# A change to a kernel

A Trainium2 kernel in raw Bass. Each change is traced through the code before it is run; then its result is given, and at the end why.

## The inputs

From the reference program:

~~~python
D_MODEL = 1024
BATCH = 1
SEQ = 512
DEPTH = 2
N_MEM = 256
HEAD_DIM = 64
N_MEM_HEADS = 4
MEM_WIDTH = N_MEM_HEADS * HEAD_DIM
CONV_WIDTH = D_MODEL - MEM_WIDTH
CONV_K = 3
N_Q_HEADS = CONV_WIDTH // HEAD_DIM
N_KV_HEADS = 4
GROUP = N_Q_HEADS // N_KV_HEADS
Q_WIDTH = N_Q_HEADS * HEAD_DIM
KV_WIDTH = N_KV_HEADS * HEAD_DIM
A_PROJ = 3 * CONV_WIDTH + MEM_WIDTH
B_PROJ = Q_WIDTH + MEM_WIDTH
WINDOW = 128
BLOCK = 128
REL_BUCKETS = 32
REL_MAX_DIST = 128
D_FF = ((8 * D_MODEL + 3 * 256 - 1) // (3 * 256)) * 256
N_A = DEPTH // 2
N_B = DEPTH - N_A
EPS = 1e-5
DEPTH_2 = 1
NSA_HEADS = 8
NSA_KV_GROUPS = 2
NSA_HEAD_DIM = 64
NSA_WIDTH = NSA_HEADS * NSA_HEAD_DIM
NSA_KV_WIDTH = NSA_KV_GROUPS * NSA_HEAD_DIM
CMP_LEN = 32
CMP_STRIDE = 16
CMP_HIDDEN = 256
SEL_BLOCK = 64
SEL_TOPN = 16
WINDOW_2 = 512
Q_BLOCK = 128
ROPE_THETA = 500000.0
ROPE_DIM = NSA_HEAD_DIM // 4
RET_HEADS = 4
RET_QK_DIM = 128
RET_V_DIM = 256
RET_QK_WIDTH = RET_HEADS * RET_QK_DIM
RET_CHUNK = 128
def setup_inputs(seed=0):
    out = dict(first_inputs(seed))
    for name, value in second_inputs(seed + 1).items():
        if name != "x":
            out[name + "_2"] = value
    return out
def setup_inputs(seed=0):
    import zlib
    import numpy as np
    out = dict(_drawn_inputs(seed))
    spreads = {}
    factors = {'kv_norm': 4.045,
     'b_sinks': 6.336,
     'mem_norm': 7.334,
     'b_nsa_gate_2': 8.0,
     'cmp_pe_k_2': 64.0,
     'cmp_pe_v_2': 8.0}
    for name, (base, spread) in spreads.items():
        noise = np.random.default_rng([zlib.crc32(name.encode()), seed]).standard_normal(out[name].shape)
        drawn = base * np.exp(spread * noise) if base else spread * noise
        out[name] = __import__('jax').numpy.asarray(drawn.astype(out[name].dtype))
    for name, factor in factors.items():
        out[name] = (out[name] * factor).astype(out[name].dtype)
    return out
~~~

## The kernel

This version passes the check below. Parts that the changes do not touch are left out, as marked.

~~~python
import math
import concourse.bass as bass
import numpy as np
from concourse import mybir
F32 = mybir.dt.float32
R32 = mybir.dt.float32r
BF16 = mybir.dt.bfloat16
ACT = mybir.ActivationFunctionType
ALU = mybir.AluOpType
AX = mybir.AxisListType
P = 128
S = 512
D = 1024
KT = D // P
NMEM = 256
HD = 64
# ... lines 17 to 19 left out
TB = S // P
# ... lines 21 to 26 left out
MASKED = -1.0e30
# ... lines 28 to 43 left out
N_SECOND = 176
N_GATE = 186
N_RET = 187
N_ZN = 203
# ... lines 48 to 53 left out
V_MIX0, V_MEM, V_FFN0, V_MIX1, V_FFN1, V_LAST, V_PRE, V_POST = range(8)
SQUARES = 9
LAST_DVE = 6
NCMP = 31
CLEN = 32
CSTRIDE = 16
GH = 4
RH = 4
RDV = 256
EMPTY = -1.0e29
TINY = float(np.finfo(np.float32).tiny)
def out_index(n):
    return n if n <= N_DOWN0 else n - 8 if n <= N_DOWN1 else n - 16
def build(nc, a, out):
    base = (nc.sbuf_base + 31) // 32 * 32
    top = [base]
    def at(name, shape, dtype, offset):
        return nc.alloc_sbuf_tensor_at(name, shape, dtype, offset=offset)
    def sb(name, shape, dtype=F32):
        size = int(np.prod(shape[1:])) * (2 if dtype == BF16 else 4)
        t = at(name, shape, dtype, top[0])
        top[0] += (size + 31) // 32 * 32
        return t
# ... lines 77 to 89 left out
    mv1 = sb("mv1", [P, 2, NMEM])
    ident = sb("ident", [P, P])
    ones = sb("ones", [P, P])
    gains = sb("gains", [P, 9, KT])
    conv_w = sb("conv_w", [P, CT, 3])
    sinks = sb("sinks", [P, 12])
    half = sb("half", [P, TB])
    acc2 = sb("acc2", [P, S])
# ... lines 98 to 113 stand in the diff
    rs = sb("rs", [P, TB])
    nmx = sb("nmx", [P, 2, TB])
    den = sb("den", [P, 2, TB])
    sq = at("sq", [P, 2, S], F32, tmp_at)
    sq2 = at("sq2", [P, 2, S], F32, tmp_at + 4096)
    g0 = top[0]
    K1 = 1024
# ... lines 121 to 156 left out
    qn = at("qn", [P, GH, S], F32, g0)
    ks = at("ks", [P, S], F32, g0 + 8 * K1)
    kw = at("kw", [P, S], F32, g0 + 10 * K1)
    windows = [at(f"windows{i}", [P, CLEN // 2, 2 * NCMP], F32, g0 + (12 + 8 * i) * K1) for i in range(2)]
    p_n = at("p_n", [P, 2, GH, S], F32, g0 + 12 * K1)
    rope_n = at("rope_n", [P, 2, S], F32, g0 + 28 * K1)
    rot_r = at("rot_r", [P, 2, S], F32, g0 + 28 * K1)
    vs = at("vs", [P, TB, P], F32, g0 + 32 * K1)
    vw = at("vw", [P, TB, P], F32, g0 + 34 * K1)
    rope_r = at("rope_r", [P, 2, S], F32, g0 + 36 * K1)
# ... lines 167 to 173 stand in the diff
    qr = at("qr", [P, RH, S], F32, g0 + 56 * K1)
    kr = at("kr", [P, RH, S], F32, g0 + 64 * K1)
    vr = at("vr", [P, TB, RH * RDV], F32, g0 + 72 * K1)
    ya_hi = at("ya_hi", [P, GH, S], R32, g0)
    ya_lo = at("ya_lo", [P, GH, S], R32, g0 + 8 * K1)
    decay = at("decay", [P, RH, S], F32, g0 + 16 * K1)
    att = at("att", [P, TB, S], F32, g0 + 24 * K1)
    on = at("on", [P, TB, RDV], F32, g0 + 32 * K1)
# ... lines 182 to 184 left out
    yb_lo = at("yb_lo", [P, KT, S], R32, g0 + 72 * K1)
    mg_hi = at("mg_hi", [P, KT, S], R32, g0)
    mg_lo = at("mg_lo", [P, KT, S], R32, g0 + 32 * K1)
# ... lines 188 to 194 stand in the diff
    raw_in = [sem(f"raw_in{i}") for i in range(RAW)]
    x_in = [sem(f"x_in{i}") for i in range(4)]
# ... lines 197 to 206 left out
    lin_read = sem("lin_read")
# ... lines 208 to 216 left out
    rstd_ready = sem("rstd_ready")
# ... lines 218 to 269 left out
    w1k_in = sem("w1k_in")
    w1v_in = sem("w1v_in")
# ... lines 272 to 275 left out
    turn_mm = sem("turn_mm")
    turn_ready = sem("turn_ready")
# ... lines 278 to 284 stand in the diff
    gate_mm = sem("gate_mm")
    gate_ready = sem("gate_ready")
    cm_scores = sem("cm_scores")
    cm_step = sem("cm_step")
    cm_exp = sem("cm_exp")
    cm_probs = sem("cm_probs")
# ... lines 291 to 302 left out
    oa_ready = sem("oa_ready")
# ... lines 304 to 325 left out
    scratch = nc.dram_tensor("rel_scratch", (12, P, NREL), F32, kind="Internal").ap()
# ... lines 327 to 337 left out
    NS = 16
    NS_FIRST, RT_FIRST = N_RET, N_ZN + 2
# ... lines 340 to 389 left out
    with nc.Block() as block:
        @block.sync
        def _(sp):
# ... lines 393 to 403 left out
            sp.dma_start(ident[:], a["ident"]).then_inc(const_in, 16)
# ... lines 405 to 425 left out
            for n in range(N_SECOND, N_GATE):
                if n == N_SECOND + RAW:
                    sp.wait_ge(lin_read, out_index(N_SECOND))
                    sp.dma_start(w1[:, 0], a["cmp_w1"][0]).then_inc(w1k_in, 16)
                if n == N_SECOND + RAW + 2:
                    sp.dma_start(w1[:, 1], a["cmp_w1"][1]).then_inc(w1v_in, 16)
# ... lines 432 to 449 left out
                sp.dma_start(out[:, k, :], x[:, k, :]).then_inc(out_done, 16)
            sp.wait_ge(out_done, 16 * KT)
# ... lines 452 to 457 stand in the diff
                pool.memset(acc[:], 0.0).then_inc(acc_ready, 1)
                pool.wait_ge(acc_ready, SQUARES * v + 1)
            def squares(v, cols=S):
                clear(v)
                for k in range(KT):
                    pool.wait_ge(sq_ready, KT * v + k + 1)
                    pool.wait_ge(acc_ready, SQUARES * v + 1 + k)
                    pool.tensor_tensor(acc[:, 0:cols], acc[:, 0:cols], sq[:, k % 2, 0:cols],
                                       ALU.add).then_inc(acc_ready, 1)
# ... lines 467 to 501 left out
            for k in range(KT):
                pool.wait_ge(sq_ready, KT * V_LAST + k + 1)
                pool.wait_ge(acc_ready, SQUARES * V_LAST + 1 + k)
                pool.tensor_tensor(acc[:], acc[:], sq[:, k % 2, :], ALU.add).then_inc(acc_ready, 1)
                pool.wait_ge(sq2_ready, k + 1)
                pool.wait_ge(acc2_ready, k + 1)
                pool.tensor_tensor(acc2[:], acc2[:], sq2[:, k % 2, :], ALU.add).then_inc(acc2_ready, 1)
            power(V_LAST)
            pool.wait_ge(norm_var, V_PRE + 1)
            pool.tensor_tensor(rs2[:], var[:], half[:], ALU.pow).then_inc(norm_pow, 1)
            for i, n in enumerate(m for t in range(N_SECOND, N_END) for m in handled(t) if m in ROPE):
                kind, dst = ROPE[n]
                pool.wait_ge(rope_in, 16 * 2)
                pool.wait_ge(lin_read, out_index(n) + 1)
# ... lines 516 to 520 left out
                pool.tensor_tensor(dst, dst, turned, ALU.add).then_inc(rope_ready, 1)
# ... lines 522 to 526 left out
            pool.wait_ge(rstd_ready, V_POST + 1)
            pool.wait_ge(x1_ready, KT)
            for k in range(LAST_DVE, KT):
                pool.tensor_tensor(yg[:, k, :], yg[:, k, :], rstd[:], ALU.mult).then_inc(fin_gain2, 1)
                pool.wait_ge(fin_gain2, k - LAST_DVE + 1)
                pool.tensor_tensor(x[:, k, :], x[:, k, :], yg[:, k, :], ALU.add).then_inc(out_part2, 1)
        @block.scalar
        def _(act):
# ... lines 535 to 556 left out
            def spread(v, dst, cols=S):
                act.wait_ge(norm_spread, v + 1)
                act.activation(dst, ps[:, stat_bank, 0:cols], ACT.Copy).then_inc(rstd_ready, 1)
            def residual(k, q, v, g, slot, first=False):
                act.wait_ge(lin_read, q + 1)
# ... lines 562 to 692 left out
            act.wait_ge(lin_read, out_index(N_QM1))
            act.wait_ge(table_out, 16)
            rows = bass.AP(tensor=scratch.tensor, offset=scratch.offset + P - 1,
                           ap=[[NREL - 1, P], [P * NREL, 12], [1, 256]])
            act.dma_start(bias[:], rows).then_inc(bias_in, 16)
# ... lines 698 to 747 left out
            act.wait_ge(lin_read, out_index(N_SECOND))
            act.dma_start(rope_n[:], a["rope"][0]).then_inc(rope_in, 16)
            act.dma_start(rope_r[:], a["rope"][1]).then_inc(rope_in, 16)
            def ns_exps(u):
                b, g, br, keys = ns_unit(u)
                act.wait_ge(ns_max, u + 1)
                if u >= 2:
                    act.wait_ge(ns_turned, GH * (u - 1))
# ... lines 756 to 759 left out
            def ns_normalise(u):
                keys = ns_unit(u)[3]
                act.wait_ge(ns_den, 2 * u + 2)
                act.wait_ge(ns_exp, GH * u + GH)
# ... lines 764 to 766 left out
            def ns_evac(u, js):
# ... lines 768 to 770 left out
                for j in js:
                    act.wait_ge(ns_turned, GH * u + j + 1)
# ... lines 773 to 775 left out
            def ns_out(u):
                b, g, br, keys = ns_unit(u)
                if g and br:
                    act.wait_ge(ns_pv, u + 1)
                    act.activation(oa[:, :, b * P:(b + 1) * P],
                                   ps[:, 1, :].rearrange("p (j t) -> p j t", j=GH), ACT.Copy)\
                        .then_inc(oa_ready, 1)
# ... lines 783 to 785 left out
            def gate_strip(n, func):
                e = gated_index(n)
                act.wait_ge(lin_read, out_index(n) + 1)
# ... lines 789 to 819 left out
            for n in range(N_SECOND, N_END):
# ... lines 821 to 833 left out
                if NS_FIRST < n <= NS_FIRST + NS:
                    ns_evac(n - 1 - NS_FIRST, (2, 3))
                if n == NS_FIRST + NS:
                    ns_out(NS - 1)
                if n == N_SECOND + 3:
# ... lines 839 to 851 stand in the diff
                    act.activation(tmp[0:24, 2, :], tmp[0:24, 2, :], ACT.Sigmoid, bias=gate_b[:])\
# ... lines 853 to 862 stand in the diff
                    act.wait_ge(ns_turned, GH * NS)
                    act.dma_start(decay[:], a["decay"]).then_inc(decay_in, 16)
# ... lines 865 to 869 left out
        def _(dve):
# ... lines 871 to 881 left out
            def variance(v, eps, tiles=TB):
                dve.wait_ge(norm_sum, v + 1)
                dve.tensor_scalar(var[:, 0:tiles], ps[:, stat_bank, 0:tiles], 1.0 / D, eps,
                                  ALU.mult, ALU.add).then_inc(norm_var, 1)
# ... lines 886 to 891 left out
            def scaled(n, bank, dst, factor=None):
# ... lines 893 to 897 left out
                ins.then_inc(lin_read, 1)
            def memory_scaled(n, bank, dst):
                dve.wait_ge(blk_done, n + 1)
                dve.tensor_tensor(dst, ps[:, bank, 0:NMEM], rmem[:], ALU.mult).then_inc(lin_read, 1)
            def residual(k, n, bank):
                dve.wait_ge(blk_done, n + 1)
                dve.tensor_tensor(x[:, k, :], x[:, k, :], ps[:, bank, :], ALU.add).then_inc(lin_read, 1)
            def mem_maxima(layer, i):
                u = 4 * layer + i
                dve.wait_ge(mem_scores, u + 1)
                dve.tensor_reduce(nmx[:, u % 2, :], ps[:, 2:4, :].rearrange("p k (b m) -> p (k b) m", b=2),
                                  AX.X, ALU.max, negate=True).then_inc(mem_max, 1)
            def mem_normalise(layer, i):
                u, pm = 4 * layer + i, (pm0, pm1)[layer]
                dve.wait_ge(mem_exp, 4 * u + 4)
                dve.reciprocal(den[:, u % 2, :], den[:, u % 2, :]).then_inc(mem_rden, 1)
# ... lines 914 to 949 left out
            def l0_epilogue(n):
                bank = bank_of(n)
# ... lines 952 to 968 left out
                elif what == 1:
                    scaled(n, bank, v_s[:])
                    dve.wait_ge(lin_read, n + 1)
                    dve.tensor_tensor(v_s[:], v_s[:], u_s[:], ALU.mult).then_inc(conv_step, 1)
# ... lines 973 to 975 left out
                    for back in (1, 2):
                        dve.wait_ge(conv_step, 5 * i + 1 + back)
                        dve.scalar_tensor_tensor(y_s[:, back:S], v_s[:, 0:S - back],
                                                 conv_w[:, i, 2 - back:3 - back], y_s[:, back:S],
                                                 ALU.mult, ALU.add).then_inc(conv_step, 1)
                else:
                    scaled(n, bank, u_s[:])
                    dve.wait_ge(lin_read, n + 1)
                    dve.tensor_tensor(y_s[:], y_s[:], u_s[:], ALU.mult).then_inc(conv_step, 1)
# ... lines 985 to 992 left out
            for n in range(N_QM0, N_OUT0 + 1):
                if n in (1, 2, 3, 4, 5, 9):
                    split(n + 1, KT * P)
                if n == 4:
                    dve.wait_ge(rstd_ready, 1)
                    for m in range(3):
                        l0_epilogue(m)
                if n == 9:
                    dve.wait_ge(rstd_ready, 2)
# ... lines 1002 to 1028 left out
            def ffn(layer, n0, v, q0):
                def body(i, first=False, last=False):
                    for j in range(2):
# ... lines 1032 to 1045 left out
                        dve.tensor_tensor(tmp[:, 2 * j + 1, :], tmp[:, 2 * j, :], tmp[:, 2 * j + 1, :],
                                          ALU.mult).then_inc(gu_ready, 1)
# ... lines 1048 to 1082 left out
            def sw_maxima(u):
# ... lines 1084 to 1098 left out
                dve.tensor_reduce(nmx[:, u % 2, 0:GROUP], s_sw[:, u % 2, :, 0:1 + keys], AX.X, ALU.max,
                                  negate=True).then_inc(sw_max, 1)
            def sw_normalise(u):
                keys = sw_unit(u)[3]
                dve.wait_ge(sw_exp, GROUP * (u + 1))
                dve.reciprocal(den[:, u % 2, 0:GROUP], den[:, u % 2, 0:GROUP]).then_inc(sw_den, 1)
                dve.wait_ge(sw_den, u + 1)
                some = GROUP - 1
                dve.tensor_tensor(p_sw[:, u % 2, 0:some, 1:1 + keys], p_sw[:, u % 2, 0:some, 1:1 + keys],
                                  den[:, u % 2, 0:some].unsqueeze(2).to_broadcast([P, some, keys]),
                                  ALU.mult).then_inc(sw_probs, 1)
# ... lines 1110 to 1134 left out
            for n in range(N_QM1, N_OUT1 + 1):
                if n == N_QM1 + 2:
                    diagonal(V_MIX1)
                    split(n + 1, KT * P)
                    dve.wait_ge(rstd_ready, V_MIX1 + 1)
# ... lines 1140 to 1162 left out
            def rotate(n):
                kind, i = ROPE[n][0], turned_before(n)[0]
                dve.wait_ge(rope_in, 16 * 2)
                if kind:
                    dve.wait_ge(lin_read, out_index(n) + 1)
# ... lines 1168 to 1171 left out
                    dve.tensor_tensor(dst[HD:P], src[0:HD], sin[0:HD], ALU.mult).then_inc(rope_sin, 1)
# ... lines 1173 to 1175 left out
                dve.tensor_tensor(strip_of(n), ps[:, turn_bank(n), :], (rope_n, rope_r)[kind][:, 1, :],
                                  ALU.mult).then_inc(rope_sin, 1)
# ... lines 1178 to 1181 left out
            def windows_of(i):
                if i == 0:
                    dve.wait_ge(rope_ready, 1)
                else:
                    dve.wait_ge(lin_read, out_index(N_SECOND + 1) + 1)
                dve.wait_ge(small2_in, 16 * 5)
                for g in range(2):
                    for odd in range(2):
                        of, to = slice(HD * g, HD * g + HD), slice(HD * odd, HD * odd + HD)
                        src = (kcr, vcr)[i][of].rearrange("p (c l o) -> p l c o", l=CSTRIDE // 2, o=2)
                        for w in range(2):
                            ls = slice(CSTRIDE // 2 * w, CSTRIDE // 2 * (w + 1))
                            place = pe2[of, i, odd, ls].unsqueeze(2).to_broadcast([HD, CSTRIDE // 2, NCMP])
# ... lines 1195 to 1223 stand in the diff
                dve.tensor_reduce(nmx[:, u % 2, :], ps[:, 2:6, 0:keys], AX.X, ALU.max, negate=True)\
                    .then_inc(ns_max, 1)
            def ns_normalise(u):
                b, g, br, keys = ns_unit(u)
                dve.wait_ge(ns_exp, GH * u + GH)
                dve.reciprocal(den[:, u % 2, :], den[:, u % 2, :]).then_inc(ns_den, 1)
                dve.wait_ge(ns_den, 2 * u + 1)
                dve.wait_ge(gate_ready, 1)
                dve.tensor_tensor(den[:, u % 2, :], den[:, u % 2, :],
                                  gate_n[:, b, 12 * g + 1 + br:12 * g + 12:3], ALU.mult).then_inc(ns_den, 1)
# ... lines 1234 to 1237 left out
            def ns_evac(u):
# ... lines 1239 to 1241 left out
                dve.wait_ge(ns_turned, GH * u + 1)
                dve.tensor_copy(pT_n[:, 0:b + 1, 0:P], ps[:, 6, 0:keys].rearrange("p (c t) -> p c t", t=P))\
                    .then_inc(ns_pTd, 1)
            def cmp_evac(u):
                if ns_unit(u)[2]:
                    dve.wait_ge(cm_turned, u // 2 + 1)
                    dve.tensor_copy(pT_c[:], ps[0:NCMP, 6, :]).then_inc(cm_pT, 1)
# ... lines 1249 to 1270 left out
            def ret_norm(h):
# ... lines 1272 to 1274 left out
                for ic in range(TB):
                    dve.tensor_scalar(on[:, ic, :], ret_bank(ic), bn2[:, h % 2, ic, 0:1],
                                      bn2[:, h % 2, ic, 1:2], ALU.subtract, ALU.mult).then_inc(rt_norm, 1)
# ... lines 1278 to 1283 left out
            def epilogue(n):
                bank, q = bank_of(n), out_index(n)
# ... lines 1286 to 1289 left out
                elif n == N_GATE:
                    dve.wait_ge(blk_done, n + 1)
                    dve.tensor_tensor(tmp[0:24, 2, :], ps[0:24, bank, :], rstd[0:24, :], ALU.mult)\
                        .then_inc(lin_read, 1)
# ... lines 1294 to 1302 left out
                elif n < N_MA or N_ZR <= n < N_MB:
                    i = n - N_ZN if n < N_MA else n - N_ZR
                    scaled(n, bank, t)
                    if n < N_MA:
                        dve.wait_ge(oa_ready, TB)
# ... lines 1308 to 1312 left out
                    dve.tensor_tensor(t, t, o, ALU.mult).then_inc(prod_ready, 1)
                    left_over(k, t, hi[:, i, :], lo[:, i, :])
                elif n < N_ZR:
# ... lines 1316 to 1318 left out
                    else:
                        dve.wait_ge(blk_done, n + 1)
                        dve.wait_ge(gated, e + 1)
                        dve.tensor_tensor(merged[:, i, :], t, ps[:, bank, :], ALU.mult).then_inc(lin_read, 1)
                elif n < N_FIN:
# ... lines 1324 to 1326 left out
                    else:
                        dve.wait_ge(blk_done, n + 1)
                        dve.wait_ge(gated, e + 1)
                        dve.tensor_tensor(t, t, ps[:, bank, :], ALU.mult).then_inc(lin_read, 1)
                        dve.wait_ge(lin_read, q + 1)
                        dve.tensor_tensor(t, t, merged[:, i, :], ALU.add).then_inc(prod_ready, 1)
                        left_over(12 + i, t, mg_hi[:, i, :], mg_lo[:, i, :])
            for n in range(N_SECOND, N_END):
                if n == N_SECOND + 3:
                    dve.wait_ge(rstd_ready, V_LAST + 1)
                    epilogue(N_SECOND)
                    epilogue(N_SECOND + 1)
                if n == N_RET + 1:
# ... lines 1340 to 1351 stand in the diff
                    ret_statistics(n - RT_FIRST - 1)
                if N_SECOND < n < N_END - 1:
                    split(n + 1, width(n + 1))
                if short(n):
# ... lines 1356 to 1361 stand in the diff
                    dve.wait_ge(norm_sum, V_PRE + 1)
                    variance(V_LAST, EPS_A)
                if n == N_SECOND + 2:
                    dve.wait_ge(norm_sum, V_PRE + 1)
                    dve.wait_ge(norm_pow, V_LAST + 1)
                    dve.tensor_tensor(rs3[:], rs[:], rs[:], ALU.mult).then_inc(pre_step, 1)
                    dve.wait_ge(pre_step, 1)
                    dve.tensor_tensor(rs3[:], rs3[:], ps[:, stat_bank, TB:2 * TB], ALU.mult)\
                        .then_inc(pre_step, 1)
                    dve.wait_ge(pre_step, 2)
                    dve.tensor_scalar(var[:], rs3[:], 1.0 / D, EPS_B, ALU.mult, ALU.add).then_inc(norm_var, 1)
                    dve.wait_ge(norm_pow, V_PRE + 1)
                    dve.tensor_tensor(rs2[:], rs2[:], rs[:], ALU.mult).then_inc(pre_step, 1)
                    dve.wait_ge(pre_step, 3)
                    diagonal(V_LAST, rs=rs2)
                if n == N_SECOND + 3:
                    dve.wait_ge(norm_spread, V_LAST + 1)
                    diagonal(V_PRE)
                for m in handled(n):
                    (rotate if m in ROPE else turn)(m)
                if N_SECOND + 4 <= n < N_SECOND + 12:
                    k = n - N_SECOND - 4
                    dve.wait_ge(rstd_ready, V_PRE + 1)
                    dve.scalar_tensor_tensor(x[:, k, :], x[:, k, :], gains[:, G_FINAL, k:k + 1], r1[:],
# ... lines 1386 to 1400 stand in the diff
                    ret_mask(n - RT_FIRST)
                if RT_FIRST + 1 <= n < RT_FIRST + 1 + RH:
# ... lines 1403 to 1407 left out
            dve.wait_ge(rstd_ready, V_POST + 1)
            dve.wait_ge(x1_ready, KT)
            for k in range(LAST_DVE):
# ... lines 1411 to 1413 left out
                dve.tensor_tensor(x[:, k, :], x[:, k, :], yg[:, k, :], ALU.add).then_inc(out_part, 1)
        @block.tensor
        def _(pe):
            def strip(n, hi, lo, bank, kt=KT, k0=0, cols=S, slot=None, start=True, stop=True,
                      ready=None, rows=P, late=None,
                      aside=None):
# ... lines 1420 to 1491 left out
            for n in range(N_QM0, N_OUT0):
# ... lines 1493 to 1500 left out
                if n == 8:
                    pe.wait_ge(rstd_ready, 1)
# ... lines 1503 to 1505 left out
                if N_MEMKV + 6 <= n <= N_MEMKV + 9:
                    t = n - N_MEMKV - 6
                    pe.wait_ge(lin_read, n - 1)
# ... lines 1509 to 1515 left out
                if n == N_CONV + 1:
                    pe.wait_ge(lin_read, N_CONV)
# ... lines 1518 to 1521 left out
                if last:
                    pe.wait_ge(lin_read, last[-1] + 1)
# ... lines 1524 to 1530 left out
            def out_phase(n0, late):
                for m in range(KT):
                    n = n0 + m
                    pe.wait_ge(lin_read, out_index(n) - (1 if m else 0))
                    strip(n, y_hi, y_lo, out_bank(n), late=None if m else late)
            def ffn(n0, v, q0, count):
                def body(i, first=False):
                    for j in range(4):
# ... lines 1539 to 1543 left out
                        if not first:
                            pe.wait_ge(lin_read, i * 4 + (q0 + j - 3))
# ... lines 1546 to 1550 left out
            def down(layer, n0, q0):
                with pe.Fori(0, KT // 2, 1) as i:
                    for j in range(2):
                        n = i * 4 + (n0 + 2 * j)
                        pe.wait_ge(lin_read, i * 2 + (q0 + j - 1))
# ... lines 1556 to 1564 left out
            def sw_scores_of(u):
# ... lines 1566 to 1572 left out
                else:
                    pe.wait_ge(mem_exp, 32)
                    pe.wait_ge(lin_read, out_index(N_Q + 2) + 1)
                if u == NSW // 2:
                    pe.wait_ge(lin_read, out_index(N_OUT1 - 1) + 1)
# ... lines 1578 to 1596 left out
            def sw_values(u):
# ... lines 1598 to 1602 left out
                elif s == 0:
                    pe.wait_ge(lin_read, out_index(N_OUT1 - (1 if u else 3)) + 1)
# ... lines 1605 to 1616 left out
            for n in range(N_QM1, N_OUT1):
# ... lines 1618 to 1621 left out
                if n in (N_KV + 4, N_KV + 5):
                    t = n - N_KV - 4
                    pe.wait_ge(lin_read, out_index(N_KV + 2 + t) + 1)
                    pe.wait_ge(vn_ready, t) if t else pe.wait_ge(rstd_ready, V_MIX1 + 1)
# ... lines 1626 to 1628 left out
                if n == N_Q - 1:
                    pe.wait_ge(lin_read, out_index(N_Q - 1))
# ... lines 1631 to 1637 left out
                if last:
                    pe.wait_ge(lin_read, out_index(last[-1]) + 1)
# ... lines 1640 to 1650 left out
            def exchange(n):
                i = turned_before(n)[0]
                pe.wait_ge(lin_read, out_index(n) + 1)
                pe.matmul(ps[:, turn_bank(n), :], perm[:, ROPE[n][0], :], strip_of(n), start=True, stop=True)\
                    .then_inc(rope_mm, 1)
            def turn(n):
                pe.wait_ge(lin_read, out_index(n) + 1)
                for b in range(TB):
                    ins = pe.transpose(ps[:, turn_bank(n), b * P:(b + 1) * P],
                                       strip_of(n)[:, b * P:(b + 1) * P], ident[:])
                ins.then_inc(turn_mm, 1)
            def bank_read(n):
                if n in ROPE:
# ... lines 1664 to 1708 stand in the diff
                if u:
                    pe.wait_ge(ns_exp, GH * u)
                for j in range(GH):
                    pe.matmul(ps[:, 2 + j, 0:keys], qn[r, j, b * P:(b + 1) * P], (ks, kw)[br][r, 0:keys],
                              start=True, stop=False)
                    ins = pe.matmul(ps[:, 2 + j, b * P:keys], ident_b, causal, start=False, stop=True)
                ins.then_inc(ns_scores, 1)
            def ns_turn(u, js):
                b, g, br, keys = ns_unit(u)
                pe.wait_ge(*((ns_probs_d, u + 1) if js[0] == 0 else (ns_probs_a, 2 * u + 2)))
                for j in js:
                    if j >= 2:
                        pe.wait_ge(*((ns_pTd, u + 1) if j == 2 else (ns_pTa, 3 * u + 1)))
                    for c in range(b + 1):
                        ins = pe.transpose(ps[:, 6 + j % 2, c * P:(c + 1) * P],
                                           p_n[:, u % 2, j, c * P:(c + 1) * P], ident[:])
                    ins.then_inc(ns_turned, 1)
# ... lines 1726 to 1741 stand in the diff
                                    start=(br == 0 and c == 0), stop=False)
                if br:
                    pe.wait_ge(cm_pT, u // 2 + 1)
                    ins = pe.matmul(o, vc[:, g, :], pT_c[:], start=False, stop=True)
# ... lines 1746 to 1787 left out
            def beside_ns(n, k):
                u = n - 1 - NS_FIRST
                if k == 0 and ns_unit(u)[2]:
                    cmp_turn(u)
                if n == NS_FIRST + NS and k == 2:
                    ns_values(NS - 1)
                if k == 2 and on_tensor(n):
                    pe.wait_ge(ns_pTa, 3 * u + 3)
                    turns(n)
            for n in range(N_SECOND, N_END):
# ... lines 1798 to 1808 left out
                if n == N_SECOND + 4:
                    pe.wait_ge(rstd_ready, V_LAST + 1)
# ... lines 1811 to 1814 left out
                if n == N_RET + 1:
                    pe.wait_ge(gate_sig, 1)
                    bank_read(N_SECOND + 9)
                    for b in range(TB):
                        ins = pe.transpose(ps[:, 6, 24 * b:24 * b + 24], tmp[0:24, 2, b * P:(b + 1) * P],
                                           ident[0:24, 0:24])
                    ins.then_inc(gate_mm, 1)
                if NS_FIRST < n <= NS_FIRST + NS:
                    u = n - 1 - NS_FIRST
# ... lines 1824 to 1830 stand in the diff
                            pe.wait_ge(cm_pT, u // 2)
                        for m in on_tensor(n - 1):
                            bank_read(m)
                        ns_turn(u, (0, 1))
                        if u < NS - 1:
                            ns_scores_of(u + 1)
# ... lines 1837 to 1851 stand in the diff
                    bank_read(N_ZN - 1)
                if RT_FIRST + 2 <= n < RT_FIRST + 2 + RH:
# ... lines 1854 to 1861 left out
                elif last:
                    pe.wait_ge(lin_read, out_index(last[-1]) + 1)
                if n == N_MA + 1:
                    pe.wait_ge(zl_ready, GH)
                if n == N_MB + 1:
                    pe.wait_ge(zl_ready, GH + KT)
                if n == N_FIN:
                    strip(n, mg_hi, mg_lo, bank_of(n), ready=(zl_ready, GH + KT))
                elif n > N_FIN:
                    strip(n, mg_hi, mg_lo, bank_of(n))
                elif N_MA <= n < N_ZR and (n - N_MA) % 2:
                    strip(n, ya_hi, ya_lo, bank_of(n), kt=GH)
                elif n >= N_MB and (n - N_MB) % 2:
                    strip(n, yb_hi, yb_lo, bank_of(n))
# ... lines 1876 to 1886 stand in the diff
def strips(w):
    k, n = w.shape
# ... lines 1889 to 1891 left out
def head_order():
    return np.concatenate([np.arange(h * HD, (h + 1) * HD) for p in zip(LOW, HIGH) for h in p])
# ... lines 1894 to 1912 left out
def rotary_tables():
# ... lines 1914 to 1918 left out
    for d in range(P):
        if d % HD < 16:
            ang = (pos * inv_n[d % 8]).astype(np.float32)
            out[0, d, 0], out[0, d, 1] = np.cos(ang), np.sin(ang) * (-1 if d % HD < 8 else 1)
# ... lines 1923 to 1925 left out
def mask_table():
    q, k = np.arange(P)[:, None], np.arange(P)[None, :]
# ... lines 1928 to 1934 stand in the diff
    diff = (np.arange(S)[None, :] - np.arange(P)[:, None]).astype(np.float32)
    out = np.exp(np.maximum(diff, 0)[:, None, :] * log_g[None, :, None]) * (diff >= 0)[:, None, :]
# ... lines 1937 to 2004 left out
~~~

## The check

Each version is built for the chip and then run in the instruction-level simulator with its race detector on. The run must end, and the outputs must be finite and agree with the reference within bounds. A version can fail by a data race, a semaphore race, a deadlock, NaN or inf, wrong values, a read of memory that it has not written, or a refusal by the build. The simulator fills memory that was never written with NaN and refuses most reads of bytes that still belong to an earlier tile. The race detector takes semaphore waits and drains, with what follows from them, as order. Queue order serves between TensorE's matmuls and transposes, except in the row-tile case below; on another engine it does not order a compute instruction's write after an earlier compute instruction's read, whatever the distance. It also counts as data races, when nothing orders them, two engines on one PSUM bank and 32-partition quadrant, reads included; two matmuls from different row tiles of one tiling mode into one bank and quadrant; and two Pool instructions in which different Q7 cores both read or both write the same 16 partitions, the cores being counted from each operand's start partition. A wait on an engine's compute instruction covers its earlier compute instructions. Most reads of SBUF or PSUM bytes last written under another tensor's name are refused, padding included.

## Change 1, to the kernel above

~~~diff
--- before.py
+++ after.py
@@ -98,16 +98,16 @@
     perm = sb("perm", [P, 2, P])
     w2 = sb("w2", [P, 2, 2, HD])
     pe2 = sb("pe2", [P, 2, 2, CLEN // 2])
-    masks = sb("masks", [P, 2 * P + TB * GH * NCMP], BF16)
+    masks = sb("masks", [P, 2 * P + TB * NCMP], BF16)
     gate_n = sb("gate_n", [P, TB, 24])
-    hid = sb("hid", [P, 2, 2 * NCMP])
-    kc = sb("kc", [P, NCMP])
+    hid = sb("hid", [P, 2, 2, 2 * NCMP])
+    kc = sb("kc", [P, 2 * NCMP])
     vc = sb("vc", [NCMP, 2, HD])
     gate_b = sb("gate_b", [24, 1])
     rs2 = sb("rs2", [P, TB])
     rs3 = sb("rs3", [P, TB])
-    nm16 = sb("nm16", [P, 16])
-    d16 = sb("d16", [P, 16])
+    nm32 = sb("nm32", [P, 32])
+    d32 = sb("d32", [P, 32])
     bn6 = sb("bn6", [P, TB, 6])
     bn2 = sb("bn2", [P, 2, TB, 2])
     var = sb("var", [P, TB])
@@ -167,7 +167,8 @@
     kcr = at("kcr", [P, S], F32, g0 + 40 * K1)
     vcr = at("vcr", [P, S], F32, g0 + 42 * K1)
     oa = at("oa", [P, GH, S], F32, g0 + 40 * K1)
-    p_c = at("p_c", [P, 2, 16, NCMP], F32, g0 + 48 * K1)
+    hidT = at("hidT", [2 * NCMP, 2, 256], F32, g0 + 16 * K1)
+    p_c = at("p_c", [P, 2, GH * 2, 2, NCMP], F32, g0 + 48 * K1)
     pT_c = at("pT_c", [NCMP, GH * P], F32, g0 + 52 * K1)
     r1 = at("r1", [P, S], F32, g0 + 54 * K1)
     w1 = at("w1", [P, 2, CLEN // 2, 256], F32, g0 + 56 * K1)
@@ -188,7 +189,7 @@
     yg = at("yg", [P, KT, S], F32, g0 + 16 * K1)
     ident_b = masks[:, 0:P]
     causal = masks[:, P:2 * P]
-    mask_c = masks[:, 2 * P:]
+    mask_c = masks[:, 2 * P:].rearrange("p (b c) -> p b c", b=TB)
     ps = nc.alloc_psum_tensor("ps", [P, 8, S], F32)
     def sem(name):
         return nc.alloc_semaphore(name)
@@ -278,7 +279,10 @@
     windows_ready = sem("windows_ready")
     cmp_hidden = sem("cmp_hidden")
     cmp_gelu = sem("cmp_gelu")
+    cmp_turned = sem("cmp_turned")
+    cmp_hid = sem("cmp_hid")
     cmp_mm = sem("cmp_mm")
+    kc_clear = sem("kc_clear")
     cmp_ready = sem("cmp_ready")
     x1_ready = sem("x1_ready")
     gate_sig = sem("gate_sig")
@@ -452,6 +456,7 @@
         @block.gpsimd
         def _(pool):
             pool.memset(ones[:], 1.0).then_inc(ones_ready, 1)
+            pool.memset(kc[:], 0.0).then_inc(kc_clear, 1)
             def clear(v):
                 if v:
                     pool.wait_ge(norm_sum, v)
@@ -839,13 +844,12 @@
                     spread(V_LAST, rstd[:])
                 if n == N_SECOND + 4:
                     spread(V_PRE, r1[:])
-                if n in (N_SECOND + 6, N_SECOND + 8):
-                    i = (n - N_SECOND - 6) // 2
-                    act.wait_ge(cmp_hidden, i + 1)
-                    if i:
-                        act.wait_ge(cmp_mm, 1)
-                    act.activation(hid[:], ps[:, 7 if i else 4, 0:4 * NCMP].rearrange("p (m c) -> p m c", m=2),
-                                   ACT.Gelu_apprx_tanh).then_inc(cmp_gelu, 1)
+                if n == N_SECOND + 8:
+                    act.wait_ge(cmp_hidden, 1)
+                    for i in range(2):
+                        rows = slice(HD * i, HD * i + 2 * NCMP)
+                        act.activation(hidT[:, i, :], ps[rows, 4, 0:256], ACT.Gelu_apprx_tanh)\
+                            .then_inc(cmp_gelu, 1)
                 if n == N_RET:
                     act.wait_ge(small2_in, 16 * 5)
                     act.wait_ge(lin_read, out_index(N_GATE) + 1)
@@ -853,10 +857,9 @@
                         .then_inc(gate_sig, 1)
                 if NS_FIRST <= n < NS_FIRST + NS:
                     ns_exps(n - NS_FIRST)
-                if NS_FIRST <= n < NS_FIRST + 2:
-                    g = n - NS_FIRST
-                    act.wait_ge(cm_step, 3 * g + 3)
-                    act.activation(p_c[:, g], p_c[:, g], ACT.Exp).then_inc(cm_exp, 1)
+                if n == NS_FIRST:
+                    act.wait_ge(cm_step, 5)
+                    act.activation(p_c[:], p_c[:], ACT.Exp).then_inc(cm_exp, 1)
                 if NS_FIRST < n < NS_FIRST + NS:
                     ns_normalise(n - NS_FIRST)
                 if n == RT_FIRST - 1:
@@ -1195,29 +1198,36 @@
                             dve.tensor_tensor(windows[i][to, ls, g * NCMP:(g + 1) * NCMP],
                                               src[:, :, w:w + NCMP, odd], place, ALU.add)\
                                 .then_inc(windows_ready, 1)
-            def cmp_maxima(g):
-                s = ps[:, 7, 0:16 * NCMP].rearrange("p (k c) -> p k c", c=NCMP)
-                dve.wait_ge(cm_scores, g + 1)
-                dve.tensor_reduce(nm16[:], s, AX.X, ALU.max, negate=True).then_inc(cm_step, 1)
-                dve.wait_ge(cm_step, 3 * g + 1)
-                dve.tensor_scalar(nm16[:], nm16[:], -EMPTY, None, ALU.min).then_inc(cm_step, 1)
-                dve.wait_ge(cm_step, 3 * g + 2)
-                dve.tensor_tensor(p_c[:, g], s, nm16[:].unsqueeze(2).to_broadcast([P, 16, NCMP]), ALU.add)\
-                    .then_inc(cm_step, 1)
-            def cmp_normalise(g):
-                dve.wait_ge(cm_exp, g + 1)
-                dve.tensor_reduce(d16[:], p_c[:, g], AX.X, ALU.add).then_inc(cm_probs, 1)
-                dve.wait_ge(cm_probs, 5 * g + 1)
-                dve.tensor_scalar(d16[:], d16[:], TINY, None, ALU.max).then_inc(cm_probs, 1)
-                dve.wait_ge(cm_probs, 5 * g + 2)
-                dve.reciprocal(d16[:], d16[:]).then_inc(cm_probs, 1)
-                dve.wait_ge(cm_probs, 5 * g + 3)
+            def cmp_maxima():
+                nm = nm32[:].rearrange("p (h k) -> p h k", h=2)
+                dve.wait_ge(cm_scores, 1)
+                for h, bank in enumerate((1, 7)):
+                    s = ps[:, bank, 0:16 * NCMP].rearrange("p (k c) -> p k c", c=NCMP)
+                    dve.tensor_reduce(nm[:, h], s, AX.X, ALU.max, negate=True).then_inc(cm_step, 1)
+                dve.wait_ge(cm_step, 2)
+                dve.tensor_scalar(nm32[:], nm32[:], -EMPTY, None, ALU.min).then_inc(cm_step, 1)
+                dve.wait_ge(cm_step, 3)
+                for h, bank in enumerate((1, 7)):
+                    s = ps[:, bank, 0:16 * NCMP].rearrange("p (k c) -> p k c", c=NCMP)
+                    dve.tensor_tensor(p_c[:, h].rearrange("p k g c -> p (k g) c"), s,
+                                      nm[:, h].unsqueeze(2).to_broadcast([P, 16, NCMP]), ALU.add)\
+                        .then_inc(cm_step, 1)
+            def cmp_normalise():
+                p = p_c[:].rearrange("p h k g c -> p (h k g) c")
+                dve.wait_ge(cm_exp, 1)
+                dve.tensor_reduce(d32[:], p, AX.X, ALU.add).then_inc(cm_probs, 1)
+                dve.wait_ge(cm_probs, 1)
+                dve.tensor_scalar(d32[:], d32[:], TINY, None, ALU.max).then_inc(cm_probs, 1)
+                dve.wait_ge(cm_probs, 2)
+                dve.reciprocal(d32[:], d32[:]).then_inc(cm_probs, 1)
+                dve.wait_ge(cm_probs, 3)
                 dve.wait_ge(gate_ready, 1)
-                w = d16[:].rearrange("p (b j) -> p b j", b=TB)
-                dve.tensor_tensor(w, w, gate_n[:, :, 12 * g:12 * g + 12:3], ALU.mult).then_inc(cm_probs, 1)
-                dve.wait_ge(cm_probs, 5 * g + 4)
-                dve.tensor_tensor(p_c[:, g], p_c[:, g], d16[:].unsqueeze(2).to_broadcast([P, 16, NCMP]),
-                                  ALU.mult).then_inc(cm_probs, 1)
+                w = d32[:].rearrange("p (b j g) -> p b j g", b=TB, j=GH)
+                gates = gate_n[:].rearrange("p b (g j r) -> p b j g r", g=2, j=GH)[:, :, :, :, 0]
+                dve.tensor_tensor(w, w, gates, ALU.mult).then_inc(cm_probs, 1)
+                dve.wait_ge(cm_probs, 4)
+                dve.tensor_tensor(p, p, d32[:].unsqueeze(2).to_broadcast([P, 32, NCMP]), ALU.mult)\
+                    .then_inc(cm_probs, 1)
             def ns_maxima(u):
                 keys = ns_unit(u)[3]
                 dve.wait_ge(ns_scores, u + 1)
@@ -1340,12 +1350,9 @@
                     dve.wait_ge(gate_mm, 1)
                     dve.tensor_copy(gate_n[:], ps[:, 6, 0:24 * TB].rearrange("p (b c) -> p b c", b=TB))\
                         .then_inc(gate_ready, 1)
-                    cmp_maxima(1)
                     ns_normalise(0)
                 if n >= N_SECOND + 3 and not short(n):
                     epilogue(n - 1)
-                if n == N_RET:
-                    cmp_maxima(0)
                 if NS_FIRST < n <= NS_FIRST + NS:
                     ns_evac(n - 1 - NS_FIRST)
                 if RT_FIRST + 1 <= n < RT_FIRST + 1 + RH:
@@ -1356,6 +1363,8 @@
                     epilogue(n - 1)
                 if NS_FIRST <= n < NS_FIRST + NS:
                     ns_maxima(n - NS_FIRST)
+                if n == NS_FIRST:
+                    cmp_maxima()
                 if NS_FIRST < n <= NS_FIRST + NS:
                     cmp_evac(n - 1 - NS_FIRST)
                 if n == N_SECOND + 1:
@@ -1386,15 +1395,21 @@
                                              ALU.mult, ALU.mult).then_inc(x1_ready, 1)
                 if n in (N_SECOND + 5, N_SECOND + 6):
                     windows_of(n - N_SECOND - 5)
-                if n == N_SECOND + 7:
+                if n == N_SECOND + 9:
+                    dve.wait_ge(cmp_turned, 1)
+                    dve.tensor_copy(hid[:].rearrange("p i m c -> p (i m c)"), ps[:, 7, 0:8 * NCMP])\
+                        .then_inc(cmp_hid, 1)
+                if n == N_GATE:
                     dve.wait_ge(cmp_mm, 1)
-                    dve.tensor_copy(kc[:], ps[:, 4, P:P + NCMP]).then_inc(cmp_ready, 1)
-                if n == N_SECOND + 9:
-                    dve.wait_ge(cmp_mm, 2)
-                    dve.tensor_copy(vc[:], ps[0:NCMP, 7, P:2 * P].rearrange("p (g d) -> p g d", g=2))\
+                    dve.wait_ge(kc_clear, 1)
+                    for g in range(2):
+                        rows = slice(HD * g, HD * g + HD)
+                        dve.tensor_copy(kc[rows, g * NCMP:(g + 1) * NCMP], ps[rows, 4, 256:256 + NCMP])\
+                            .then_inc(cmp_ready, 1)
+                    dve.tensor_copy(vc[:], ps[0:NCMP, 7, 256:256 + P].rearrange("p (g d) -> p g d", g=2))\
                         .then_inc(cmp_ready, 1)
-                if NS_FIRST < n <= NS_FIRST + 2:
-                    cmp_normalise(n - 1 - NS_FIRST)
+                if n == NS_FIRST + 1:
+                    cmp_normalise()
                 if NS_FIRST < n < NS_FIRST + NS:
                     ns_normalise(n - NS_FIRST)
                 if RT_FIRST <= n < RT_FIRST + RH:
@@ -1664,45 +1679,51 @@
                     pe.wait_ge(rope_ready, read_of(n)[0])
                 else:
                     pe.wait_ge(turn_ready, read_of(n)[1])
-            def hidden(i, k):
-                if k == 0:
-                    pe.wait_ge((w1k_in, w1v_in)[i], 16)
-                    pe.wait_ge(windows_ready, 8 * (i + 1))
-                    pe.wait_ge(rstd_ready, V_PRE + 1)
-                m = k // 4
-                for l in range(k % 4 * CLEN // 8, (k % 4 + 1) * CLEN // 8):
-                    ins = pe.matmul(ps[:, (4, 7)[i], m * 2 * NCMP:(m + 1) * 2 * NCMP],
-                                    w1[:, i, l, m * P:(m + 1) * P], windows[i][:, l, :],
-                                    start=(l == 0), stop=(l == CLEN // 2 - 1))
-                if k == KT - 1:
-                    ins.then_inc(cmp_hidden, 1)
-            def compressed(i):
-                pe.wait_ge(cmp_gelu, i + 1)
-                for g in range(2):
+            def hidden():
+                pe.wait_ge(w1k_in, 16)
+                pe.wait_ge(w1v_in, 16)
+                pe.wait_ge(windows_ready, 16)
+                for l in range(CLEN // 2):
+                    for i in range(2):
+                        ins = pe.matmul(ps[HD * i:HD * i + 2 * NCMP, 4, 0:256], windows[i][:, l, :], w1[:, i, l, :],
+                                        start=(l == 0), stop=(l == CLEN // 2 - 1))
+                ins.then_inc(cmp_hidden, 1)
+            def hidden_turn():
+                pe.wait_ge(cmp_gelu, 2)
+                pe.wait_ge(rstd_ready, V_PRE + 1)
+                for i in range(2):
                     for m in range(2):
-                        inner = hid[:, m, g * NCMP:(g + 1) * NCMP]
-                        if i == 0:
-                            o = ps[HD * g:HD * g + HD, 4, P:P + NCMP]
-                            ins = pe.matmul(o, w2[:, 0, m, :], inner, start=(m == 0), stop=(m == 1))
-                        else:
-                            o = ps[0:NCMP, 7, P + g * HD:P + (g + 1) * HD]
-                            ins = pe.matmul(o, inner, w2[:, 1, m, :], start=(m == 0), stop=(m == 1))
+                        c = (2 * i + m) * 2 * NCMP
+                        ins = pe.transpose(ps[:, 7, c:c + 2 * NCMP], hidT[:, i, m * P:(m + 1) * P],
+                                           ident[0:2 * NCMP, 0:2 * NCMP])
+                ins.then_inc(cmp_turned, 1)
+            def compressed():
+                pe.wait_ge(cmp_hid, 1)
+                for i in range(2):
+                    for g in range(2):
+                        for m in range(2):
+                            inner = hid[:, i, m, g * NCMP:(g + 1) * NCMP]
+                            if i == 0:
+                                o = ps[HD * g:HD * g + HD, 4, 256:256 + NCMP]
+                                ins = pe.matmul(o, w2[:, 0, m, :], inner, start=(m == 0), stop=(m == 1))
+                            else:
+                                o = ps[0:NCMP, 7, 256 + g * HD:256 + (g + 1) * HD]
+                                ins = pe.matmul(o, inner, w2[:, 1, m, :], start=(m == 0), stop=(m == 1))
                 ins.then_inc(cmp_mm, 1)
-            def cmp_scores(g, at):
-                if at == 0:
-                    if g == 0:
-                        pe.wait_ge(cmp_ready, 2)
-                        bank_read(N_SECOND + 7)
-                    else:
-                        pe.wait_ge(cm_step, 3)
-                    pe.matmul(ps[:, 7, 0:16 * NCMP], ident_b, mask_c, start=True, stop=False)
-                for k in range(16 * at // KT, 16 * (at + 1) // KT):
-                    b, j = k // GH, k % GH
-                    ins = pe.matmul(ps[:, 7, k * NCMP:(k + 1) * NCMP],
-                                    qn[HD * g:HD * g + HD, j, b * P:(b + 1) * P], kc[HD * g:HD * g + HD, :],
-                                    start=False, stop=(k == 15))
-                if at == KT - 1:
-                    ins.then_inc(cm_scores, 1)
+            def cmp_scores():
+                pe.wait_ge(cmp_ready, 3)
+                bank_read(N_SECOND + 7)
+                pe.wait_ge(lin_read, out_index(N_SECOND + 9) + 1)
+                for h, bank in enumerate((1, 7)):
+                    pe.matmul(ps[:, bank, 0:16 * NCMP].rearrange("p (b k c) -> p b k c", b=2, k=8), ident_b,
+                              mask_c[:, 2 * h:2 * h + 2, :].unsqueeze(2).to_broadcast([P, 2, 8, NCMP]),
+                              start=True, stop=False)
+                    for k in range(2 * GH):
+                        b, j = 2 * h + k // GH, k % GH
+                        ins = pe.matmul(ps[:, bank, 2 * k * NCMP:2 * (k + 1) * NCMP],
+                                        qn[:, j, b * P:(b + 1) * P], kc[:],
+                                        start=False, stop=(k == 2 * GH - 1))
+                ins.then_inc(cm_scores, 1)
             def ns_scores_of(u):
                 b, g, br, keys = ns_unit(u)
                 r = slice(HD * g, HD * g + HD)
@@ -1726,16 +1747,17 @@
             def cmp_turn(u):
                 b, g, br, keys = ns_unit(u)
                 pe.wait_ge(ns_pTa, 3 * u + 2)
-                pe.wait_ge(cm_probs, 5 * (g + 1))
+                pe.wait_ge(cm_probs, 5)
                 for j in range(GH):
-                    ins = pe.transpose(ps[0:NCMP, 6, j * P:(j + 1) * P], p_c[:, g, b * GH + j, :], ident[:])
+                    ins = pe.transpose(ps[0:NCMP, 6, j * P:(j + 1) * P], p_c[:, b // 2, b % 2 * GH + j, g, :],
+                                       ident[:])
                 ins.then_inc(cm_turned, 1)
             def ns_values(u):
                 b, g, br, keys = ns_unit(u)
                 pe.wait_ge(ns_pTd, u + 1)
                 pe.wait_ge(ns_pTa, 3 * u + 3)
                 if g == 0 and br == 0:
-                    pe.wait_ge(oa_ready, b) if b else pe.wait_ge(cmp_ready, 2)
+                    pe.wait_ge(oa_ready, b) if b else pe.wait_ge(cm_step, 5)
                 o = ps[HD * g:HD * g + HD, 1, :]
                 for c in range(b + 1):
                     ins = pe.matmul(o, (vs, vw)[br][:, c, g * HD:(g + 1) * HD], pT_n[:, c, :],
@@ -1824,7 +1846,7 @@
                     if u == 0:
                         pe.wait_ge(gate_ready, 1)
                         ns_scores_of(1)
-                        pe.wait_ge(cm_step, 6)
+                        pe.wait_ge(cm_step, 5)
                         ns_turn(0, (0, 1))
                     else:
                         if ns_unit(u - 1)[2]:
@@ -1837,15 +1859,18 @@
                     ns_turn(u, (2, 3))
                 if n == NS_FIRST:
                     pe.wait_ge(lin_read, out_index(N_GATE) + 1)
-                    pe.wait_ge(cmp_ready, 2)
+                    pe.wait_ge(cmp_ready, 3)
                     bank_read(N_SECOND + 8)
                     ns_scores_of(0)
+                    cmp_scores()
                 if not NS_FIRST < n <= NS_FIRST + NS:
                     turns(n)
-                if n == N_SECOND + 7:
-                    compressed(0)
+                if n == N_SECOND + 8:
+                    hidden()
                 if n == N_SECOND + 9:
-                    compressed(1)
+                    hidden_turn()
+                if n == N_GATE:
+                    compressed()
                 if n == RT_FIRST:
                     pe.wait_ge(ns_exp, GH * NS)
                     pe.wait_ge(oa_ready, TB)
@@ -1876,11 +1901,7 @@
                 else:
                     strip(n, a_hi, a_lo, bank_of(n), ready=(a_lo_ready, 4 * KT) if n == N_SECOND else None,
                           rows=24 if n == N_GATE else P,
-                          aside=(lambda k, n=n: beside_ns(n, k)) if NS_FIRST < n <= NS_FIRST + NS else
-                          {N_SECOND + 6: lambda k: hidden(0, k),
-                           N_SECOND + 8: lambda k: hidden(1, k),
-                           N_GATE: lambda k: cmp_scores(0, k),
-                           N_RET: lambda k: cmp_scores(1, k)}.get(n))
+                          aside=(lambda k, n=n: beside_ns(n, k)) if NS_FIRST < n <= NS_FIRST + NS else None)
             post_sums(KT - 2)
             post_sums(KT - 1)
             spread(V_POST)
@@ -1928,7 +1949,7 @@
     causal = np.where(k <= q, 0.0, MASKED)
     t = np.arange(TB)[None, :, None, None] * P + np.arange(P)[:, None, None, None]
     end = np.arange(NCMP)[None, None, None, :] * CSTRIDE + CLEN - 1
-    cmp = np.where(end <= t, 0.0, MASKED) + np.zeros((P, TB, GH, NCMP))
+    cmp = np.where(end <= t, 0.0, MASKED)
     return np.concatenate([np.eye(P), causal, cmp.reshape(P, -1)], 1).astype(mybir.dt.np(BF16))
 def decays():
     log_g = np.log(np.float32(1.0) - np.float32(2.0) ** (np.float32(-5.0) - np.arange(RH, dtype=np.float32)))
~~~

### Trace

1. Diff order.
 - Shapes: `masks` drops GH, `hid` becomes [P,2,2,62], `kc` [P,62], `nm32`/`d32` [P,32].
 - New `hidT` [62,2,256] at g0+16K; `p_c` is re-shaped at g0+48K; `mask_c` becomes a [P,TB,31] view.
 - New semaphores `cmp_turned`, `cmp_hid`, `kc_clear`; Pool clears `kc`.
 - ACT: both Gelus at N_SECOND+8 from bank 4; a single Exp over `p_c`.
 - DVE: single `cmp_maxima()` over banks 1 and 7, single `cmp_normalise()`; new `hid` copy; `kc` copied in two halves, then `vc`.
 - PE: `hidden` and `cmp_scores` leave the strips' `aside` and become separate calls, `hidden_turn` is new and `compressed` becomes a single call; `cmp_turn`, `ns_values` and the unit-0 wait get new indices or counts.
 - Host: the mask table loses its GH repeat.

2. Can `hidden()` accumulate two groups in bank 4? i=0 writes partitions 0..61 and i=1 writes 64..125, 256 columns each. The Trainium skill's PSUM page puts the zero region at bank × written quadrants, so the `start` matmuls clear quadrants 0-1 and 2-3 separately. For l=0, 1, ..., 15 the groups alternate without clearing each other. Contraction is 128 rows for both, so no two row tiles meet. Stationary [128,62] and moving [128,256] give [62,256], as addressed.

3. Inputs of `hidden`: `windows_of` increments 2·2·2=8 per i, so 16 means both tables are complete. Both w1 DMAs are waited on separately. The `rstd_ready` wait moved to `hidden_turn`. Does bank 4 lose its protection if it held statistics? DVE waits `rstd_ready, V_PRE + 1` at N_SECOND+4, before issuing `windows_of` at +5 and +6, so the windows wait carries that order too.

4. `hidT` takes 2·256·4=2048 bytes, g0+16K to 18K. `windows0` ends at 12K+3968, below 16K; `windows1` starts at 20K. `p_n` covers 12K to 28K, but its first write needs `ns_max`, from `ns_scores`, issued after `cmp_ready` 3, hence after the transposes. Earlier-phase tenants are declared in omitted lines; the chain through strips and windows precedes this write.

5. Gelu reads partitions 0..61, then 64..125, writing 0..61 of `hidT`. Both starts are quadrant starts. `cmp_gelu` reaches 2, as `hidden_turn` waits. The four transposes use a [62,128] input and a 62×62 identity, giving [128,62] at columns 0, 62, 124, 186. The copy reads 8·31=248 columns: exactly those written. All bytes of `hid` are written under its own name.

6. `compressed()` waits for `cmp_hid`. For i=0, g=0 and g=1 use quadrants 0-1 and 2-3, columns 256..286 of bank 4. For i=1 both use rows 0..30 of bank 7, columns 256..319 and 320..383, one group completed before the next; a bit clear does not erase data. One `cmp_mm` increment matches one wait.

7. Does the zero padding of `kc` exist in time? Pool memsets all [P,62]; DVE waits `kc_clear`, then writes rows 0..63 columns 0..30 and rows 64..127 columns 31..61. With `vc` that is three `cmp_ready` increments, matching both waits for 3. The two Pool memsets have the same partition ownership per core.

8. Scores: full-K `qn` against block-diagonal `kc` yields columns g·31+c. For k=0 the range is 0..61, k=3 is 186..247, k=7 is 434..495. The mask matmul covers 2·8·31=496 columns, with a zero step across eight copies; three free dimensions. `start` appears there only, all later matmuls add. The host table has 128+128+124=380 columns, equal to `masks`.

9. Bank 1 and bank 7 reuse. Strips come at the end of a PE iteration. At NS_FIRST, N_GATE's read is awaited, and `cmp_scores` adds N_SECOND+9's. Bank 7's `vc` read is covered by `cmp_ready` 3. `ns_values(0)` waits `cm_step` 5, after both DVE reads of bank 1. Is strip N_RET in bank 1? `bank_of` is left out; nothing printed places it there. The old unit-0 wait before strip N_RET+1 becomes 5, still the end of DVE's reads of bank 7. `turn_bank` is left out too; no printed line puts a late turn in bank 4.

10. `cmp_maxima`: two reductions bring `cm_step` to 2, the clamp to 3, the adds to 5. Waits for 2 and 3 separate dependent DVE instructions. Exp waits 5. Each add has one PSUM input. `p_c[:]` is contiguous, 992 elements in four free dimensions; the skill's SBUF page describes a 4-D operand layout with partitions carried separately.

11. `cmp_normalise`: h·8+(b%2)·4+j flattens to b·4+j, so `d32` is (b j g). `gate_n` channels are 12g+3j+r, and the rearrange to b j g r at r=0 selects strides 24, 3, 12. Three free dimensions each. Counts 1,2,3,4 are waited on before each dependent step, and 5 frees `cmp_turn`. That transpose picks `b // 2`, `b % 2 * GH + j`, `g`: b=0 gives half 0, b=3,j=3 gives half 1, slot 7. Correct.

12. Deadlock: PE at +8 runs `hidden` before strip +8; ACT at +8 consumes it; PE at +9 turns before strip +9, whose split DVE made at +8. DVE at +9 performs its split before waiting `cmp_turned`. At N_GATE `compressed` likewise precedes the strip and needs only DVE's earlier `cmp_hid`. At N_RET the scores precede the strip; DVE waits `ns_scores`, then `cm_scores`, both issued by then. ACT sends the gate signal before its exps, and PE needs `gate_ready` only in the next iteration. No cycle appears.

13. Space: `masks` shrinks by 744 bytes, while `hid`, `kc`, `nm32` and `d32` grow by 496+124+128=748. Negligible, apart from padding.

14. Weighing: the printed counts, layouts and waits close. The riskiest new access is `cmp_scores` in bank 1, closed by `pe.wait_ge(lin_read, out_index(N_SECOND + 9) + 1)` before it and `cm_step` 5 after it, subject to omitted bank maps. The forecast is that the version passes.

Verdict before the run: it passes the check (chance of passing: 80 in 100).

### Result

The version passed the check. It also gave the right result on a Trainium2 chip.

## Why change 1 passed

A near version failed with a data race:

~~~text
PsumBankConflict: PSUM bank conflict (core 0): PE WRITE(ps) and the earlier PE WRITE(ps) both use PSUM bank 7, partitions 0-31, and nothing orders them: the earlier instruction is PE instruction #5097 and engine PE is only synchronized with PE instructions through #5070. PSUM collision: two Tensor Engine matmuls from different row tiles (stationary operands at SBUF partitions 0 and 64, tiling mode 64x128) write the same PSUM bank quadrant (partitions 0-127 and 0-127) without ordering. The PE array runs different row tiles of one tiling mode concurrently; on trn2 this is NRT error 1004 (PSUM_COLLISION) at 4 or more fp32 columns per matmul and silently wrong sums at 1-2 columns.
[cut]
~~~

From that version to this one (the hunks that bear on the fault; 4 others are left out):

~~~diff
--- before.py
+++ after.py
@@ -168,5 +168,5 @@
     vcr = at("vcr", [P, S], F32, g0 + 42 * K1)
     oa = at("oa", [P, GH, S], F32, g0 + 40 * K1)
-    hidT = at("hidT", [P, 256], F32, g0 + 16 * K1)
+    hidT = at("hidT", [2 * NCMP, 2, 256], F32, g0 + 16 * K1)
     p_c = at("p_c", [P, 2, GH * 2, 2, NCMP], F32, g0 + 48 * K1)
     pT_c = at("pT_c", [NCMP, GH * P], F32, g0 + 52 * K1)
@@ -849,5 +849,5 @@
                     for i in range(2):
                         rows = slice(HD * i, HD * i + 2 * NCMP)
-                        act.activation(hidT[rows, :], ps[rows, 4, 0:256], ACT.Gelu_apprx_tanh)\
+                        act.activation(hidT[:, i, :], ps[rows, 4, 0:256], ACT.Gelu_apprx_tanh)\
                             .then_inc(cmp_gelu, 1)
                 if n == N_RET:
@@ -1689,9 +1693,8 @@
                 pe.wait_ge(rstd_ready, V_PRE + 1)
                 for i in range(2):
-                    rows = slice(HD * i, HD * i + 2 * NCMP)
                     for m in range(2):
                         c = (2 * i + m) * 2 * NCMP
-                        ins = pe.transpose(ps[:, 7, c:c + 2 * NCMP], hidT[rows, m * P:(m + 1) * P],
-                                           ident[rows, rows])
+                        ins = pe.transpose(ps[:, 7, c:c + 2 * NCMP], hidT[:, i, m * P:(m + 1) * P],
+                                           ident[0:2 * NCMP, 0:2 * NCMP])
                 ins.then_inc(cmp_turned, 1)
             def compressed():
~~~

The place that could most easily break is `hidden_turn`. Its four transposes all write bank 7, all 128 partitions, 62 fp32 columns each, with no wait between them. The PSUM page and the message give the rule: two TensorE writes from different row tiles of one tiling mode into one bank and quadrant collide when nothing orders them, and queue order does not serve there.

The row tile comes from where the stationary operand starts in SBUF. Here `hidT` is `[2 * NCMP, 2, 256]`, and `hidT[:, i, m * P:(m + 1) * P]` with `ident[0:2 * NCMP, 0:2 * NCMP]` starts at partition 0 for both i. All four transposes share one row tile, so queue order is enough. ACT moves the i=1 rows down: it reads `ps[rows, 4, 0:256]` at 64..125 and writes `hidT` at 0..61.

The near version kept `hidT[rows, ...]` and `ident[rows, rows]`, with rows 64..125 for i=1. That fits the message: stationary operands at SBUF partitions 0 and 64, mode 64x128, both writing bank 7. The pair is likely the last i=0 and the first i=1 transpose; the message numbers only the earlier of the two, #5097.

Four other hunks of that diff are left out, so what they change cannot be read here. The printed hunks alone put all four transposes in one row tile.

The trace in hindsight. The verdict was right, but the deciding risk was not the one named. Step 5 states the facts that matter, "input and a 62×62 identity" with `hidT` on partitions 0..61, yet never asks about row tiles for the transposes; step 2 asks it only of `hidden()`. Step 14's "riskiest new access" is `cmp_scores`, while the near version failed in bank 7 with stationary operands at 0 and 64.

Step 7, "The two Pool memsets have the same partition ownership per core", holds: both start at partition 0.

Step 13's "496+124+128=748" recounts correctly: 496, 124, and 64+64.

Steps 4 and 9 rested on left-out lines: the earlier tenants of g0+16K, `bank_of` and `turn_bank`. The pass settles these for the simulator's check, and the chip run gave the right result.

To carry over. When transposes or matmuls of one tiling mode that share a PSUM bank and quadrant take stationary slices from different start partitions, bring them to one row tile or put a wait or an explicit drain between them, since TensorE queue order does not cover different row tiles of one tiling mode.
